# A change to a kernel

A Trainium2 kernel in raw Bass. Each change is traced through the code before it is run; then its result is given, and at the end why.

## The inputs

From the reference program:

~~~python
D_MODEL = 2048
BATCH = 1
SEQ = 256
DEPTH = 2
DEC_BATCH = 8
DEC_SEQ = 8
PAST_LEN = 2048
PAGE_SIZE = 128
N_A_LAYERS = DEPTH // 2
N_B_LAYERS = DEPTH - N_A_LAYERS
CONV_A_WIDTH = 31
FFN_CONV_WIDTH = 3
D_FF = ((8 * D_MODEL // 3 + 255) // 256) * 256
HEAD_DIM = 64
N_HEADS = D_MODEL // HEAD_DIM
N_KV_HEADS = max(1, N_HEADS // 8)
GROUP = N_HEADS // N_KV_HEADS
WINDOW = 128
BLOCK = WINDOW
DN_ALPHA = (2.0 * DEPTH) ** 0.25
DN_BETA = (8.0 * DEPTH) ** -0.25
LN_EPS = 1e-5
NEG_BIG = -1e30
kernel_name = 'yoco_conformer_swa_sink_decoder_step'
_drawn_inputs = setup_inputs
def setup_inputs(seed: int = 0) -> dict:
    key = jax.random.key(seed)
    ks = jax.random.split(key, 32)
    nrm = lambda k, shape, scale: jax.random.normal(k, shape, dtype=jnp.float32) * scale
    D, F, KVW = D_MODEL, D_FF, N_KV_HEADS * HEAD_DIM
    return {
        'x_prompt': nrm(ks[0], (BATCH, SEQ, D), 1.0),
        'x_sample': nrm(ks[1], (DEC_BATCH, DEC_SEQ, D), 1.0),
        'state_conv_a': nrm(ks[2], (N_A_LAYERS, DEC_BATCH, CONV_A_WIDTH - 1, D), 0.5),
        'state_ffn_conv': nrm(ks[3], (DEPTH, DEC_BATCH, FFN_CONV_WIDTH - 1, F), 1.0),
        'cache_k_win': nrm(ks[4], (DEC_BATCH, WINDOW, N_KV_HEADS, HEAD_DIM), 1.0),
        'cache_v_win': nrm(ks[5], (DEC_BATCH, WINDOW, N_KV_HEADS, HEAD_DIM), 1.0),
        'a_w_in': nrm(ks[6], (N_A_LAYERS, D, 2 * D), D ** -0.5),
        'a_b_in': nrm(ks[7], (N_A_LAYERS, 2 * D), 0.02),
        'a_w_dw': nrm(ks[8], (N_A_LAYERS, CONV_A_WIDTH, D), CONV_A_WIDTH ** -0.5),
        'a_b_dw': nrm(ks[9], (N_A_LAYERS, D), 0.02),
        'a_norm_g': 1.0 + nrm(ks[10], (N_A_LAYERS, D), 0.02),
        'a_norm_b': nrm(ks[11], (N_A_LAYERS, D), 0.02),
        'a_w_out': nrm(ks[12], (N_A_LAYERS, D, D), D ** -0.5 * DN_BETA),
        'a_b_out': nrm(ks[13], (N_A_LAYERS, D), 0.02),
        'w_kv': nrm(ks[14], (D, 2 * KVW), D ** -0.5),
        'b_w_q': nrm(ks[15], (N_B_LAYERS, D, N_HEADS * HEAD_DIM), D ** -0.5),
        'b_sinks': nrm(ks[16], (N_B_LAYERS, N_HEADS), 0.5),
        'b_w_o': nrm(ks[17], (N_B_LAYERS, N_HEADS * HEAD_DIM, D), (N_HEADS * HEAD_DIM) ** -0.5 * DN_BETA),
        'f_w_up': nrm(ks[18], (DEPTH, D, 2 * F), D ** -0.5),
        'f_w_dw': nrm(ks[19], (DEPTH, FFN_CONV_WIDTH, F), FFN_CONV_WIDTH ** -0.5),
        'f_b_dw': nrm(ks[20], (DEPTH, F), 0.02),
        'f_w_down': nrm(ks[21], (DEPTH, F, D), F ** -0.5 * DN_BETA),
        'ln_mix_g': 1.0 + nrm(ks[22], (DEPTH, D), 0.02),
        'ln_mix_b': nrm(ks[23], (DEPTH, D), 0.02),
        'ln_ffn_g': 1.0 + nrm(ks[24], (DEPTH, D), 0.02),
        'ln_ffn_b': nrm(ks[25], (DEPTH, D), 0.02),
    }
def setup_inputs(seed=0):
    import zlib
    import numpy as np
    out = dict(_drawn_inputs(seed))
    spreads = {}
    factors = {'a_b_dw': 5.772,
     'a_norm_g': 8.0,
     'a_norm_b': 8.0,
     'a_b_out': 3.623,
     'b_sinks': 4.59,
     'f_b_dw': 8.0}
    for name, (base, spread) in spreads.items():
        noise = np.random.default_rng([zlib.crc32(name.encode()), seed]).standard_normal(out[name].shape)
        drawn = base * np.exp(spread * noise) if base else spread * noise
        out[name] = __import__('jax').numpy.asarray(drawn.astype(out[name].dtype))
    for name, factor in factors.items():
        out[name] = (out[name] * factor).astype(out[name].dtype)
    return out
~~~

## The kernel

This version passes the check below. Parts that the changes do not touch are left out, as marked.

~~~python
from contextlib import ExitStack, nullcontext
from collections import namedtuple
import numpy as np
import concourse.bass as bass
from concourse import mybir
F32 = mybir.dt.float32
F32R = mybir.dt.float32r
ALU = mybir.AluOpType
ACT = mybir.ActivationFunctionType
AXX = mybir.AxisListType.X
P = 128
D = 2048
KD = D // P
SEQ = 256
NB, NQ = 8, 8
NS = NB * NQ
T = SEQ + NS
# ... lines 18 to 25 left out
NSEG = T // SEG
PSEG = SEQ // SEG
SEGW = HIST + SEG
HD = 64
NH = 32
WINDOW = 128
SKEYS = WINDOW + NQ
ALPHA = float((2.0 * LAYERS) ** 0.25)
EPS = 1e-5
QSCALE = float(HD ** -0.5)
BATCHES = [(0, 1), (1, 2), (2, 4), (4, 8), (8, 12), (12, 16)]
NBT = len(BATCHES)
POOL_TAPS = 12
POOL_ADDS = POOL_TAPS - 1
DVE_TAPS = CW - POOL_TAPS
MASKED = 1e35
TX = T + 2
DEFERRED = 7
LATE = [(0, 3), (3, 6), (6, 9), (9, 12), (12, 16)]
NLATE = len(LATE)
MID = [(0, 3), (3, 6), (6, 8), (8, 10), (10, 12), (12, 14), (14, 16)]
GQ = KD // 2
UNITS = 2
ROUNDS = 2 * NB // UNITS
Phase = namedtuple("Phase", "name base groups kt")
def phases():
    out, base = {}, 0
    order = [("w_in", 2 * KD, 8), ("w_out", KD, 8)]
    for l in range(LAYERS):
        if l == 1:
            order += [("w_kv", 4, 8), ("w_q", KD, 8), ("w_o0", KD, 4), ("w_o1", KD, 4)]
        for h in range(2):
            order += [(f"up{l}{h}", 2 * HALF, 8), (f"down{l}{h}", KD, HALF // 2)]
    for name, groups, kt in order:
        out[name] = Phase(name, base, groups, kt)
        base += groups
    return out
PARAMS = [("b_in", (2 * KD, 1)), ("w_dw", (KD, CW)), ("b_dw", (KD, 1)), ("norm_g", (KD, 1)), ("norm_b", (KD, 1)),
          ("b_out", (KD, 1)), ("f_w_dw", (LAYERS * KF, FW)), ("f_b_dw", (LAYERS * KF, 1)),
          ("mix_g", (LAYERS * KD, 1)), ("mix_b", (LAYERS * KD, 1)), ("ffn_g", (LAYERS * KD, 1)),
          ("ffn_b", (LAYERS * KD, 1)), ("sinks", (NH, 1)), ("sinks_s", (2, 1))]
CONSTS = [("ident", (P,)), ("ones_mean", (P,)), ("ones_tile", (P,)), ("dist", (3, P)), ("dist_s", (SKEYS + WINDOW,)),
          ("negslope", (NH, 1)), ("negslope_s", (2, 1)), ("eps", (1,)), ("own_rows", (UNITS,))]
def columns(table):
    at, out = 0, {}
    for name, shape in table:
        n = int(np.prod(shape))
        out[name] = (at, n, shape)
        at += n
    return out, at
def trunk_kernel(nc, io):
    ph = phases()
    pcols, n_params = columns(PARAMS)
    ccols, n_consts = columns(CONSTS)
    with ExitStack() as ctx:
        def sb(name, shape, dt=F32):
            return ctx.enter_context(nc.sbuf_tensor(name, shape, dt))
        def sem(name):
            return ctx.enter_context(nc.semaphore(name))
        def bank(name):
            return ctx.enter_context(nc.psum_tensor(name, [P, 512], F32))
        xr = sb("xr", [P, KD, T])
        xhx = sb("xh", [P, KD, TX], F32R)
        xlx = sb("xl", [P, KD, TX], F32R)
        xh, xl = xhx[:, :, 0:T], xlx[:, :, 0:T]
        CHUNK = HALF // 2 * P
        w_raw = sb("w_raw", [P, 4, CHUNK])
        w_hi = sb("w_hi", [P, 4, CHUNK], F32R)
        w_lo = sb("w_lo", [P, 4, CHUNK], F32R)
        params = sb("params", [P, n_params])
        consts = sb("consts", [P, n_consts])
        work = sb("work", [P, 2, T])
        rows4 = sb("rows4", [P, 4, T])
        acc_sum, acc_sq, shift, rstd = (rows4[:, i, :] for i in range(4))
        probs_t = rows4[:, :, :].rearrange("p a b -> p (a b)")[:, 0:6 * P]
        ffn_in = sb("ffn_in", [P, KF, NB, FW - 1])
        ffn_out = sb("ffn_out", [P, KF, NB + 1, FW - 1])
        gate_s = sb("gate_s", [P, NB, FW - 1 + NQ])
        with nc.sbuf_tensor("conv_y", [P, KD, T], F32) as conv_y, \
                nc.sbuf_tensor("u_pad", [P, HIST + T], F32) as u_pad, \
                nc.sbuf_tensor("u_seg", [P, NSEG, SEGW], F32) as u_seg, \
                nc.sbuf_tensor("hist", [P, KD, NB, HIST], F32) as hist, \
                nc.sbuf_tensor("prods", [P, POOL_TAPS, T], F32) as prods:
            pass
        with nc.sbuf_tensor("k_t", [P, 2, T], F32) as k_t, \
                nc.sbuf_tensor("kc_t", [P, 2, NB, SKEYS], F32) as kc_t, \
                nc.sbuf_tensor("v_c", [P, NB, 4 * HD], F32) as v_c, \
                nc.sbuf_tensor("v_p", [P, 2, 4 * HD], F32) as v_p, \
                nc.sbuf_tensor("v_n", [P, NB // UNITS, 4 * HD], F32) as v_n, \
                nc.sbuf_tensor("qo", [P, KD, T], F32) as qo, \
                nc.sbuf_tensor("q_st", [P, 2, SEQ], F32) as q_st, \
                nc.sbuf_tensor("q_s", [P, 2, NB, 8, NQ], F32) as q_s, \
                nc.sbuf_tensor("probs", [P, 2, 3, P], F32) as probs, \
                nc.sbuf_tensor("smx", [P, 6, 6], F32) as smx, \
                nc.sbuf_tensor("q_shift", [P, T], F32) as q_shift, \
                nc.sbuf_tensor("sinks_raw", [P, NH + 2, 1], F32) as sinks_raw, \
                nc.sbuf_tensor("q_cols", [P, 2], F32) as q_cols, \
                nc.sbuf_tensor("mrow", [P, T], F32) as mrow:
            pass
        with nc.sbuf_tensor("behind_h", [P, DEFERRED, 2, T], F32R), \
                nc.sbuf_tensor("ux", [P, 2, KD, TX], F32R) as ux:
            pass
        h_split = sb("h_split", [P, HALF, 2, T], F32R)
        hh, hl = h_split[:, :, 0, :], h_split[:, :, 1, :]
        uxh, uxl = ux[:, 0, :, :], ux[:, 1, :, :]
        unscaled = {1: (uxh, uxl, "mix", 0), 2: (xhx, xlx, "ffn", 0), 3: (uxh, uxl, "mix", 1)}
        acc = [bank("acc0"), bank("acc1")]
        sc = [bank("sc0"), bank("sc1")]
        pt = [bank("pt0"), bank("pt1")]
        ot = bank("ot")
        st = bank("st")
        def par(name):
            a, n, shape = pcols[name]
            return params[:, a:a + n].rearrange("p (i t) -> p i t", t=shape[1])
        def const(name):
            a, n, shape = ccols[name]
            v = consts[:, a:a + n]
            return v.rearrange("p (i t) -> p i t", t=shape[1]) if len(shape) == 2 else v
        ident, ones_mean, ones_tile = const("ident"), const("ones_mean"), const("ones_tile")
        v_t = work[:, :, :]
        probs_s = [ffn_out[:, :, :, :].rearrange("p a b c -> p (a b c)")[:, b * UNITS * SKEYS:(b + 1) * UNITS * SKEYS]
                   .rearrange("p (u k) -> p u k", u=UNITS) for b in range(2)]
        work_flat = work[:, :, :].rearrange("p a b -> p (a b)")
        s_probs_t, s_probs_tn = work_flat[:, 0:UNITS * P], work_flat[:, UNITS * P:2 * UNITS * P]
        s_negmax, s_rowsum, s_sinkexp = smx[:, 1, 4:6], smx[:, 2, 4:6], smx[:, 3, 4:6]
        s_denom, s_rdenom = smx[:, 4, 4:6], smx[:, 5, 4:6]
        rowmax, negmax = smx[:, 0, :], smx[:, 1, 0:4]
        rowsum, sinkexp = smx[:, 2, 0:4], smx[:, 3, 0:4]
        denom, rdenom = smx[:, 4, 0:4], smx[:, 5, 0:4]
        raw_loaded = [sem(f"raw_loaded{s}") for s in range(4)]
        hi_ready, lo_ready = sem("hi_ready"), sem("lo_ready")
        multiplied = sem("multiplied")
        bank_read = [sem("bank_read0"), sem("bank_read1")]
        x_loaded = [sem(f"x_loaded{b}") for b in range(NBT)]
        tables_loaded = sem("tables_loaded")
        rhs_hi_ready, rhs_ready = sem("rhs_hi_ready"), sem("rhs_ready")
        zero_ready = sem("zero_ready")
        hist_loaded, state_saved, useg_built = sem("hist_loaded"), sem("state_saved"), sem("useg_built")
        prod_ready, parts_joined = sem("prod_ready"), sem("parts_joined")
        products_summed, sum_taken = sem("products_summed"), sem("sum_taken")
        dve_taps, pool_taps, conv0_done = sem("dve_taps"), sem("pool_taps"), sem("conv0_done")
        shift_ready, shift_taken, shifted = sem("shift_ready"), sem("shift_taken"), sem("shifted")
        squared, square_added = sem("squared"), sem("square_added")
        sum_added, sq_added = sem("sum_added"), sem("sq_added")
        mean_taken = sem("mean_taken")
        mean_ready, mean_squared, moments_ready = sem("mean_ready"), sem("mean_squared"), sem("moments_ready")
        var_ready, std_ready, rstd_ready = sem("var_ready"), sem("std_ready"), sem("rstd_ready")
        centered, scaled, applied = sem("centered"), sem("scaled"), sem("applied")
        ffn_in_loaded, ffn_out_saved = sem("ffn_in_loaded"), sem("ffn_out_saved")
        gate_taken, taps_done, gelu_done = sem("gate_taken"), sem("taps_done"), sem("gelu_done")
        h_hi_ready, h_ready = sem("h_hi_ready"), sem("h_ready")
        cache_loaded, kv_saved = sem("cache_loaded"), sem("kv_saved")
        v_transposed, v_taken = sem("v_transposed"), sem("v_taken")
        new_keys_placed, q_ready = sem("new_keys_placed"), sem("q_ready")
        q_shift_ready, sinks_scaled, q_cols_taken = sem("q_shift_ready"), sem("sinks_scaled"), sem("q_cols_taken")
        scores_ready, scores_read, softmax_step = sem("scores_ready"), sem("scores_read"), sem("softmax_step")
        exp_done, probs_turned, probs_taken = sem("exp_done"), sem("probs_turned"), sem("probs_taken")
        out_ready, out_read = sem("out_ready"), sem("out_read")
        s_scores_ready, s_scores_read, s_step = sem("s_scores_ready"), sem("s_scores_read"), sem("s_step")
        s_exp_done, s_turned, s_taken = sem("s_exp_done"), sem("s_turned"), sem("s_taken")
        s_out_ready, s_out_read = sem("s_out_ready"), sem("s_out_read")
        att_hi_ready, att_ready = sem("att_hi_ready"), sem("att_ready")
        last_applied, y_saved = sem("last_applied"), sem("y_saved")
        ux_hi_ready, ux_ready, rows_ready = sem("ux_hi_ready"), sem("ux_ready"), sem("rows_ready")
        fix_step, gate_fixed = sem("fix_step"), sem("gate_fixed")
        mid_fix, mid_scaled, mid_shifted, mid_applied = (sem(f"mid_{n}") for n in ("fix", "scaled", "shifted", "applied"))
        late_scaled, late_shifted = sem("late_scaled"), sem("late_shifted")
        late_applied, late_hi_ready, late_ready = sem("late_applied"), sem("late_hi_ready"), sem("late_ready")
        def chunk(p, ip, par_, j):
            return 2 * p.base + 4 * ip + 2 * par_ + j
        def splits(p, ip, par_, j):
            if p.base == 0 and isinstance(ip, int) and ip == 0:
                return 2 * j + par_ + 1
            return chunk(p, ip, par_, j) + 1
        def group_done(p, ip, par_):
            return chunk(p, ip, par_, 0) + 2
        def bank_count(p, ip):
            return p.base // 2 + ip + 1
        RHS_X, RHS_CONV = 0, NBT
        ATT = [(slice(0, 2), slice(0, SEQ)), (slice(2, GQ), slice(0, SEQ)), (slice(0, GQ), slice(SEQ, T)),
# ... lines 206 to 211 stand in the diff
            return slice(WINDOW * (1 - u), WINDOW * (1 - u) + NQ)
        def own(v):
            return v.rearrange("p a (i u) k -> p a i u k", u=UNITS)
        def s_units(h):
            a, first = h // (ROUNDS // 2), UNITS * (h % (ROUNDS // 2))
            return a, [first + u for u in range(UNITS)]
        def over_tiles(row, n):
            return bass.AP(row.tensor, row.offset, [row.ap[0], [0, n], [1, T]])
        order = list(ph.values())
        after = {a.name: b for a, b in zip(order, order[1:])}
        block = ctx.enter_context(nc.Block())
        @block.sync
        def _(sp):
            def load(p, ip, par_, wait=True, chunks=(0, 1)):
                for j in chunks:
                    slot, n = 2 * par_ + j, p.kt * P
                    if wait:
                        sp.wait_ge(lo_ready, splits(p, ip - 1, par_, j) if p.base == 0 and isinstance(ip, int)
                                   else chunk(p, ip, par_, j) - 3)
                    sp.dma_start(w_raw[:, slot, 0:n], io[p.name][2 * ip + par_, :, j * n:(j + 1) * n]
                                 ).then_inc(raw_loaded[slot], 16)
            for p in order:
                first = 0
                if p.base == 0:
                    def load_x(b):
                        lo, hi = BATCHES[b]
                        sp.dma_start(xr[:, lo:hi, :], io["x"][:, lo:hi, :]).then_inc(x_loaded[b], 16)
                    load(p, 0, 0, wait=False, chunks=(0,))
                    load_x(0)
                    load(p, 0, 1, wait=False, chunks=(0,))
                    for b in range(1, NBT - 2):
                        load_x(b)
                    load(p, 0, 0, wait=False, chunks=(1,))
                    load_x(NBT - 2)
                    load(p, 0, 1, wait=False, chunks=(1,))
                    load_x(NBT - 1)
                    first = 2
                    load(p, 1, 0)
                    sp.dma_start(params[:, :], io["params"]).then_inc(tables_loaded, 16)
                    sp.dma_start(consts[:, :], io["consts"]).then_inc(tables_loaded, 16)
                    sp.dma_start(hist[:, 0, :, :], io["conv_state"][:, 0]).then_inc(hist_loaded, 16)
                    load(p, 1, 1)
                    sp.dma_start(hist[:, 1:KD, :, :], io["conv_state"][:, 1:KD]).then_inc(hist_loaded, 16)
                with sp.Fori(first, p.groups // 2) as ip:
                    load(p, ip, 0)
                    load(p, ip, 1)
            for lo, hi in BATCHES[2:]:
                lo = 0 if lo == 2 else lo
                if hi < KD:
                    sp.wait_ge(applied, KD + hi)
                else:
                    sp.wait_ge(last_applied, hi - lo)
                sp.dma_start(io["y"][:, lo:hi, :], xr[:, lo:hi, :]).then_inc(y_saved, 16)
            sp.wait_ge(y_saved, 16 * (NBT - 2))
        @block.gpsimd
        def _(pool):
            def conv_taps(i):
                for n in range(1, POOL_TAPS):
                    pool.wait_ge(prod_ready, POOL_TAPS * i + n + 1)
                    if n > 1:
                        pool.wait_ge(pool_taps, POOL_ADDS * i + n - 1)
                    pool.tensor_tensor(prods[:, n, :], prods[:, n, :], prods[:, n - 1, :], ALU.add
                                       ).then_inc(pool_taps, 1)
            conv_taps(0)
            pool.dma_start(ffn_in[:, :, :, :], io["ffn_state"][0]).then_inc(ffn_in_loaded, 16)
            pool.dma_start(io["kc_out"], io["k_cache"][:, NQ:WINDOW, :]).then_inc(kv_saved, 16)
            pool.dma_start(io["vc_out"], io["v_cache"][:, NQ:WINDOW, :]).then_inc(kv_saved, 16)
            with pool.Fori(1, KD - 1) as i:
                conv_taps(i)
            pool.wait_ge(h_ready, KF)
            pool.dma_start(io["ffn_state_out"][0], ffn_out[:, :, :, :]).then_inc(ffn_out_saved, 16)
            pool.dma_start(ffn_in[:, :, :, :], io["ffn_state"][1]).then_inc(ffn_in_loaded, 16)
            pool.wait_ge(multiplied, 2 * ph["w_kv"].base)
            for u in range(UNITS):
                pool.dma_start(own(kc_t[:, :, :, :])[:, :, :, u, cached(u)], own(io["k_cache_t"])[:, :, :, u, :]
                               ).then_inc(cache_loaded, 16)
            pool.dma_start(v_c[:, :, :], io["v_cache"].rearrange("n k c -> k n c")).then_inc(cache_loaded, 16)
            pool.wait_ge(bank_read[0], bank_count(ph["w_kv"], 1))
            pool.wait_ge(bank_read[1], bank_count(ph["w_kv"], 1))
# ... lines 291 to 298 left out
        def _(pe):
# ... lines 300 to 306 left out
                    if rhs_wait is not None:
                        pe.wait_ge(rhs_wait[0], rhs_wait[1] + k + 1)
                    wh, wl = w_hi[:, slot, i * P:(i + 1) * P], w_lo[:, slot, i * P:(i + 1) * P]
                    out = acc[par_][:, 0:width]
                    first, last = k == 0, k == 2 * p.kt - 1
                    pe.matmul(out, wh, hi[:, k, 0:width], start=first, stop=False)
                    pe.matmul(out, wh, lo[:, k, 0:width], start=False, stop=False)
                    mm = pe.matmul(out, wl, hi[:, k, 0:width], start=False, stop=last)
                mm.then_inc(multiplied, 1)
            def project_group(p, ip, par_, hi, lo, rhs_wait=None, width=T):
                for j in range(2):
                    project_chunk(p, ip, par_, j, hi, lo, rhs_wait, width)
            def project_first_pair(p, hi, lo, event):
                for par_ in range(2):
                    if p.base:
                        pe.wait_ge(bank_read[par_], bank_count(p, 0) - 1)
                for b, (first, end) in enumerate(BATCHES):
                    pe.wait_ge(rhs_ready, event + b + 1)
                    for par_ in range(2):
                        for k in range(first, end):
                            j, i = k // p.kt, k % p.kt
                            if i == 0:
                                pe.wait_ge(lo_ready, splits(p, 0, par_, j))
                            slot = 2 * par_ + j
                            wh, wl = w_hi[:, slot, i * P:(i + 1) * P], w_lo[:, slot, i * P:(i + 1) * P]
                            out = acc[par_][:, 0:T]
                            pe.matmul(out, wh, hi[:, k, :], start=(k == 0), stop=False)
                            pe.matmul(out, wh, lo[:, k, :], start=False, stop=False)
                            mm = pe.matmul(out, wl, hi[:, k, :], start=False, stop=(k == KD - 1))
                            if i == p.kt - 1:
                                n = {(0, 0): 1, (1, 0): 0, (0, 1): 2, (1, 1): 1}[(par_, j)]
                                if n:
                                    mm.then_inc(multiplied, n)
            def project_pairs(p, hi, lo, last=None, first=1):
                with pe.Fori(first, p.groups // 2 - (last is not None)) as ip:
                    project_group(p, ip, 0, hi, lo)
                    project_group(p, ip, 1, hi, lo)
                if last is not None:
                    ip = p.groups // 2 - 1
                    project_group(p, ip, 0, hi, lo)
                    project_chunk(p, ip, 1, 0, hi, lo)
                    last()
                    project_chunk(p, ip, 1, 1, hi, lo)
            def project(p, hi, lo, rhs_wait):
                project_group(p, 0, 0, hi, lo, rhs_wait)
                project_group(p, 0, 1, hi, lo)
                project_pairs(p, hi, lo)
            def find_shift(p, n):
                pe.wait_ge(bank_read[0], bank_count(p, 0))
                pe.matmul(st[:, 0:T], ones_tile, xr[:, 0, :], start=True, stop=True).then_inc(shift_ready, 1)
            def project_residual(p, hi, lo, n, event=None, rhs_wait=None):
                if event is None:
                    project_group(p, 0, 0, hi, lo, rhs_wait)
                    project_group(p, 0, 1, hi, lo)
                else:
                    project_first_pair(p, hi, lo, event)
                find_shift(p, n)
                def sum_moments():
                    pe.wait_ge(sum_added, (KD - 2) * n)
                    pe.wait_ge(shift_taken, n)
                    pe.matmul(st[:, 0:T], ones_mean, acc_sum, start=True, stop=False)
                    pe.wait_ge(sq_added, (KD - 2) * n)
                    pe.matmul(ot[:, 0:T], ones_mean, acc_sq, start=True, stop=False)
                project_pairs(p, hi, lo, last=sum_moments)
                if n == 4:
                    finish_moments(p, n)
            def finish_moments(p, n):
                pe.wait_ge(bank_read[1], bank_count(p, p.groups // 2 - 1))
                pe.matmul(st[:, 0:T], ones_mean, xr[:, KD - 1, :], start=False, stop=True).then_inc(mean_ready, 1)
                pe.wait_ge(squared, KD * (n + 1))
                pe.matmul(ot[:, 0:T], ones_mean, work[:, 1, :], start=False, stop=True).then_inc(moments_ready, 1)
            p = ph["w_in"]
            def add_moments(i, between=None):
                first, last = isinstance(i, int) and i == 0, isinstance(i, int) and i == KD - 1
                pe.wait_ge(shifted, i + 1)
                mm = pe.matmul(st[:, 0:T], ones_mean, conv_y[:, i, :], start=first, stop=last)
                if last:
                    mm.then_inc(mean_ready, 1)
                if between:
                    between()
# ... lines 387 to 392 stand in the diff
            project_chunk(p, 2, 0, 0, xh, xl)
            pe.wait_ge(tables_loaded, 32)
            pe.wait_ge(conv0_done, 1)
            pe.matmul(pt[1][:, 0:T], ones_tile, conv_y[:, 0, :], start=True, stop=True).then_inc(shift_ready, 1)
            project_chunk(p, 2, 0, 1, xh, xl)
            project_group(p, 2, 1, xh, xl)
            add_moments(0)
            with pe.Fori(3, KD) as ip:
                project_group(p, ip, 0, xh, xl)
                project_group(p, ip, 1, xh, xl)
                add_moments(ip - 2)
            def sum_products():
                for n in range(POOL_TAPS):
                    pe.wait_ge(prod_ready, POOL_TAPS * (KD - 1) + n + 1)
                    pe.matmul(pt[0][:, 0:T], ident, prods[:, n, :], start=(n == 0),
# ... lines 408 to 413 stand in the diff
                    up, down = ph[f"up{l}{h}"], ph[f"down{l}{h}"]
                    if h == 0:
                        project_chunk(up, 0, 0, 0, uxh, uxl, rhs_wait=(ux_ready, KD * 2 * l), width=TX)
                        finish_moments(before, 2 * l + 1)
                        project_chunk(up, 0, 0, 1, uxh, uxl, rhs_wait=(ux_ready, KD * 2 * l), width=TX)
                        project_group(up, 0, 1, uxh, uxl, width=TX)
                        with pe.Fori(1, DEFERRED) as ip:
                            project_group(up, ip, 0, uxh, uxl, width=TX)
                            project_group(up, ip, 1, uxh, uxl, width=TX)
                        pe.wait_ge(late_ready, NLATE * (l + 1))
                        project_pairs(up, xh, xl, first=DEFERRED)
                        project(down, hh, hl, (h_ready, KF * l))
                    else:
                        project(up, xh, xl, None)
                        project_residual(down, hh, hl, 2 * l + 2, rhs_wait=(h_ready, KF * l + HALF))
            ffn(0, ph["w_out"])
            p = ph["w_kv"]
            project_chunk(p, 0, 0, 0, xhx, xlx, rhs_wait=(ux_ready, KD), width=TX)
            finish_moments(ph["down01"], 2)
            project_chunk(p, 0, 0, 1, xhx, xlx, rhs_wait=(ux_ready, KD), width=TX)
            project_group(p, 0, 1, xhx, xlx, width=TX)
            project_group(p, 1, 0, xhx, xlx, width=TX)
            project_group(p, 1, 1, xhx, xlx, width=TX)
            p = ph["w_q"]
            def turn_v():
                pe.wait_ge(bank_read[0], bank_count(ph["w_kv"], 1))
                pe.wait_ge(bank_read[1], bank_count(ph["w_kv"], 1))
                for b in range(2):
                    for a in range(2):
                        pe.transpose(pt[0][:, b * 256 + a * P:b * 256 + (a + 1) * P],
                                     v_t[:, a, b * P:(b + 1) * P], ident)
                rows = UNITS * NQ
                for m in range(NB // UNITS):
                    dst, at = [pt[1], ot][m // 2], (m % 2) * 256
                    for a in range(2):
                        tr = pe.transpose(dst[0:rows, at + a * P:at + (a + 1) * P],
                                          v_t[:, a, SEQ + m * rows:SEQ + (m + 1) * rows], ident)
                tr.then_inc(v_transposed, 1)
            def scores(pair, par_, a, first=False):
                t = 2 * pair + par_
                pe.wait_ge(q_ready, t + 1)
                if not first:
                    pe.wait_ge(scores_read, 2 * t)
                for r in range(2):
                    rows = slice(HD * r, HD * r + HD)
                    pe.matmul(sc[r][:, 0:P], q_st[rows, par_, 0:P], k_t[rows, a, 0:P], start=True, stop=True)
                    pe.matmul(sc[r][:, P:3 * P], q_st[rows, par_, P:2 * P], k_t[rows, a, 0:2 * P],
                              start=True, stop=True).then_inc(scores_ready, 1)
            def turn_probs(pair, par_, first=False):
                t = 2 * pair + par_
                if first:
                    pe.wait_ge(v_taken, 1)
                pe.wait_ge(softmax_step, 10 * t + 10)
                for r in range(2):
                    for c in range(3):
                        tr = pe.transpose(pt[r][:, c * P:(c + 1) * P], probs[:, r, c, :], ident)
                tr.then_inc(probs_turned, 1)
            def weigh_values(pair, par_, a, first=False):
                t = 2 * pair + par_
                pe.wait_ge(probs_taken, t + 1)
                if not first:
                    pe.wait_ge(out_read, t)
                rows = [slice(HD * r, HD * r + HD) for r in range(2)]
                head = [slice((2 * a + r) * HD, (2 * a + r + 1) * HD) for r in range(2)]
                for r in range(2):
                    pe.matmul(ot[rows[r], 0:2 * P], v_p[:, 0, head[r]], probs_t[:, 3 * r * P:(3 * r + 2) * P],
                              start=True, stop=False)
                for r in range(2):
                    mm = pe.matmul(ot[rows[r], P:2 * P], v_p[:, 1, head[r]], probs_t[:, (3 * r + 2) * P:(3 * r + 3) * P],
                                   start=False, stop=True)
                mm.then_inc(out_ready, 1)
            def sample_scores(h):
                a, batch = s_units(h)
                bank = s_bank(h)
                if h % (ROUNDS // 2) == 0:
                    for par_ in range(2):
                        pe.wait_ge(bank_read[par_], bank_count(ph["w_q"], (a + 1) * KD // 4 - 1))
                if h == 0:
                    pe.wait_ge(cache_loaded, 48)
                    pe.wait_ge(new_keys_placed, UNITS)
# ... lines 494 to 587 left out
        def _(act):
# ... lines 589 to 618 left out
            def unscaled_hi(n, k):
                hi, _, name, l = unscaled[n]
                act.activation(hi[:, k, 0:T], xr[:, k, :], ACT.Identity, scale=par(name + "_g")[:, k + KD * l, :]
                               ).then_inc(ux_hi_ready, 1)
            def unscaled_columns(n):
                hi, _, name, l = unscaled[n]
# ... lines 625 to 650 left out
            act.wait_ge(zero_ready, 2)
# ... lines 652 to 666 left out
            act.wait_ge(zero_ready, 1)
# ... lines 668 to 671 left out
            def glu(i, end, first=False):
# ... lines 673 to 679 left out
                if not first:
                    act.wait_ge(dve_taps, DVE_TAPS * i)
                    act.wait_ge(prod_ready, POOL_TAPS * i)
# ... lines 683 to 692 left out
                for n in range(POOL_TAPS):
                    tap = DVE_TAPS + n
                    if not first and n < POOL_TAPS - 1:
# ... lines 696 to 698 left out
                    act.activation(prods[:, n, :].rearrange("p (s q) -> p s q", q=SEG), u_seg[:, :, tap:tap + SEG],
# ... lines 700 to 712 left out
            act.wait_ge(products_summed, POOL_TAPS)
            act.wait_ge(shifted, KD - 1)
            act.copy(prods[:, POOL_TAPS - 1, :], pt[0][:, 0:T]).then_inc(sum_taken, 1)
# ... lines 716 to 819 left out
            def take_probs(pair, par_):
# ... lines 821 to 824 left out
                act.copy(probs_t[:, 0:3 * P], pt[0][:, 0:3 * P])
                act.copy(probs_t[:, 3 * P:6 * P], pt[1][:, 0:3 * P]).then_inc(probs_taken, 1)
# ... lines 827 to 856 left out
            def find_q_shift(ip, par_):
# ... lines 858 to 861 left out
                act.activation(q_shift[:, :], mrow[:, :], ACT.Identity, bias=q_cols[:, 1:2], scale=q_cols[:, 0:1]
# ... lines 863 to 889 left out
            act.copy(v_p[:, :, :], pt[0][:, :].rearrange("p (b c) -> p b c", b=2))
            new = slice(0, UNITS * NQ)
            for d, src in enumerate([pt[1], ot]):
# ... lines 893 to 939 left out
        def _(dve):
# ... lines 941 to 964 left out
            def find_rstd(n):
# ... lines 966 to 971 left out
                dve.scalar_tensor_tensor(mrow[:, :] if n == 2 else shift, shift, -1.0, rstd, ALU.mult, ALU.mult
# ... lines 973 to 977 left out
                dve.scalar_tensor_tensor(lo[:, k, 0:T], xr[:, k, :], par(name + "_g")[:, k + KD * l, :],
                                         hi[:, k, 0:T].bitcast(F32), ALU.mult, ALU.subtract).then_inc(ux_ready, 1)
            def unscaled_columns(n):
                hi, lo, name, l = unscaled[n]
                for c, which in enumerate(("_g", "_b")):
                    dve.wait_ge(ux_hi_ready, (KD + 2) * (n - 1) + c + 1)
                    dve.tensor_tensor(lo[:, :, T + c:T + c + 1], par(name + which)[:, KD * l:KD * (l + 1), :],
                                      hi[:, :, T + c:T + c + 1], ALU.subtract)
            def late_rows(l, s):
                lo, hi = LATE[s]
                dve.tensor_tensor(xr[:, lo:hi, :], xr[:, lo:hi, :], over_tiles(rstd, hi - lo), ALU.mult
                                  ).then_inc(late_scaled, 1)
                dve.wait_ge(late_scaled, NLATE * l + s + 1)
                dve.tensor_tensor(xr[:, lo:hi, :], xr[:, lo:hi, :], over_tiles(shift, hi - lo), ALU.add
                                  ).then_inc(late_shifted, 1)
            def late_lo(l, s):
                lo, hi = LATE[s]
                dve.wait_ge(late_hi_ready, NLATE * l + s + 1)
                dve.tensor_tensor(xl[:, lo:hi, :], xr[:, lo:hi, :], xh[:, lo:hi, :], ALU.subtract
                                  ).then_inc(late_ready, 1)
            def fix_gate(l, i):
                steps = 4 * (DEFERRED * l + i)
                if KF * l + i:
                    dve.wait_ge(h_ready, KF * l + i)
                dve.tensor_tensor(work[:, 1, :], acc[0][:, 0:T], rstd, ALU.mult).then_inc(fix_step, 1)
                dve.wait_ge(fix_step, steps + 1)
                dve.scalar_tensor_tensor(acc[0][:, 0:T], shift, acc[0][:, T:T + 1], work[:, 1, :], ALU.mult, ALU.add
                                         ).then_inc(fix_step, 1)
                dve.wait_ge(fix_step, steps + 2)
                dve.tensor_scalar(acc[0][:, 0:T], acc[0][:, 0:T], acc[0][:, T + 1:T + 2], None, ALU.add
                                  ).then_inc(gate_fixed, 1)
            def fix_value(l, i):
                steps = 4 * (DEFERRED * l + i)
                dve.tensor_tensor(work[:, 1, :], acc[1][:, 0:T], rstd, ALU.mult).then_inc(fix_step, 1)
                dve.wait_ge(fix_step, steps + 3)
                dve.scalar_tensor_tensor(acc[1][:, 0:T], shift, acc[1][:, T:T + 1], work[:, 1, :], ALU.mult, ALU.add
                                         ).then_inc(fix_step, 1)
                dve.wait_ge(fix_step, steps + 4)
            def norm(n, src, nxt, rhs):
                m = n // 4
                def center(bt):
                    lo, hi = BATCHES[bt]
                    dve.tensor_tensor(src[:, lo:hi, :], src[:, lo:hi, :], over_tiles(shift, hi - lo),
                                      ALU.subtract).then_inc(centered, 1)
                dve.wait_ge(mean_taken, n + 1)
                center(0)
                dve.wait_ge(moments_ready, n + 1)
                dve.wait_ge(mean_squared, n + 1)
                dve.tensor_tensor(rstd, ot[:, 0:T], work[:, 0, :], ALU.subtract).then_inc(var_ready, 1)
                center(1)
                center(2)
                dve.wait_ge(std_ready, n + 1)
                dve.reciprocal(rstd, rstd).then_inc(rstd_ready, 1)
                dve.wait_ge(rstd_ready, n + 1)
                def scale(bt):
                    lo, hi = BATCHES[bt]
                    dve.wait_ge(centered, NBT * m + bt + 1)
                    dve.tensor_tensor(src[:, lo:hi, :], src[:, lo:hi, :], over_tiles(rstd, hi - lo),
                                      ALU.mult).then_inc(scaled, 1)
                def lo_part(bt):
                    if rhs is not None:
                        rhs_lo(rhs, bt, src)
                scale(0)
                scale(1)
                lo_part(0)
                scale(2)
                lo_part(1)
                for bt in range(3, NBT):
                    center(bt)
                    scale(bt)
                    if bt == 4 and nxt:
                        split_lo(nxt, 0, 1, chunks=(1,))
                    lo_part(bt - 1)
                lo_part(NBT - 1)
                if rhs is None:
                    lo, hi = BATCHES[-1]
                    dve.wait_ge(scaled, NBT * (m + 1))
                    for k in range(lo, hi):
                        at = k + KD * (LAYERS - 1)
                        dve.tensor_scalar(src[:, k, :], src[:, k, :], par("ffn_g")[:, at, :], par("ffn_b")[:, at, :],
# ... lines 1058 to 1063 stand in the diff
                if bt == 0:
                    split_lo(ph["w_in"], 0, 1, chunks=(0,))
                if bt == 3:
                    split_lo(ph["w_in"], 0, 0, chunks=(1,))
                if bt == 4:
                    split_lo(ph["w_in"], 0, 1, chunks=(1,))
            split_lo(ph["w_in"], 1, 0, chunks=(0,))
            dve.wait_ge(tables_loaded, 32)
            p = ph["w_in"]
            def gate(i):
                dve.wait_ge(bank_read[0], bank_count(p, i))
                dve.wait_ge(multiplied, group_done(p, i, 1))
                dve.scalar_tensor_tensor(u_pad[:, HIST:HIST + T], acc[1][:, 0:T], par("b_in")[:, i, :], work[:, 0, :],
                                         ALU.add, ALU.mult).then_inc(bank_read[1], 1)
            def conv_taps(i, first=False):
                dve.wait_ge(useg_built, i + 1)
                sums = [b[:, 0:T].rearrange("p (s q) -> p s q", q=SEG) for b in sc]
                w = par("w_dw")[:, i, :]
                steps = DVE_TAPS * i
                dve.tensor_scalar(sums[0], u_seg[:, :, 0:SEG], w[:, 0:1], par("b_dw")[:, i, :], ALU.mult, ALU.add
                                  ).then_inc(dve_taps, 1)
                if first:
                    dve.tensor_scalar(sums[1], u_seg[:, :, 1:1 + SEG], w[:, 1:2], None, ALU.mult).then_inc(dve_taps, 1)
                else:
                    dve.wait_ge(shifted, i)
                    tile_mean = pt[1][:, 0:T].rearrange("p (s q) -> p s q", q=SEG)
                    dve.scalar_tensor_tensor(sums[1], u_seg[:, :, 1:1 + SEG], w[:, 1:2], tile_mean,
                                             ALU.mult, ALU.subtract).then_inc(dve_taps, 1)
                for tap in range(2, DVE_TAPS):
                    dst = sums[tap % 2]
                    dve.wait_ge(dve_taps, steps + tap - 1)
                    dve.scalar_tensor_tensor(dst, u_seg[:, :, tap:tap + SEG], w[:, tap:tap + 1], dst,
                                             ALU.mult, ALU.add).then_inc(dve_taps, 1)
            def conv(i, end):
                split_next(p, i, 0, end)
                gate(i)
                if not end:
                    split_next(p, i, 1, end)
                join(i - 1)
                conv_taps(i)
            def join(i, done=shifted):
                dve.wait_ge(dve_taps, DVE_TAPS * (i + 1))
                if isinstance(i, int) and i == KD - 1:
                    dve.wait_ge(sum_taken, 1)
                else:
                    dve.wait_ge(pool_taps, POOL_ADDS * (i + 1))
                dve.tensor_tensor(conv_y[:, i, :], sc[0][:, 0:T], prods[:, POOL_TAPS - 1, :], ALU.add
                                  ).then_inc(parts_joined, 1)
                dve.wait_ge(parts_joined, i + 1)
                dve.tensor_tensor(conv_y[:, i, :], sc[1][:, 0:T], conv_y[:, i, :], ALU.add).then_inc(done, 1)
            split_next(p, 0, 0, False, chunks=(1,))
            gate(0)
            split_next(p, 0, 1, False)
            conv_taps(0, first=True)
            split_next(p, 1, 0, False)
            gate(1)
            join(0, conv0_done)
            split_next(p, 1, 1, False)
            dve.wait_ge(shift_ready, 1)
            dve.tensor_tensor(conv_y[:, 0, :], conv_y[:, 0, :], pt[1][:, 0:T], ALU.subtract).then_inc(shifted, 1)
            conv_taps(1)
            pairs(p, conv, first=2)
            join(KD - 1)
            split_next(p, KD - 1, 1, True, chunks=(0,))
            norm(0, conv_y, after[p.name], RHS_CONV)
            def add_projection(p, ip, par_, scale):
                k = 2 * ip + par_
                dve.wait_ge(multiplied, group_done(p, ip, par_))
                dve.scalar_tensor_tensor(xr[:, k, :], xr[:, k, :], scale, acc[par_][:, 0:T],
                                         ALU.mult, ALU.add).then_inc(bank_read[par_], 1)
            def residual(p, scale, n, side_by_side=True):
                late = n in unscaled
                if side_by_side:
                    split_next(p, 0, 0, False, chunks=(0,))
                add_projection(p, 0, 0, scale)
                split_next(p, 0, 0, False, chunks=(1,) if side_by_side else (0, 1))
                add_projection(p, 0, 1, scale)
                split_next(p, 0, 1, False)
                dve.wait_ge(shift_ready, n + 1)
# ... lines 1143 to 1255 left out
            def fix_bank(par_, steps):
                dve.tensor_tensor(acc[par_][:, 0:T], acc[par_][:, 0:T], rstd, ALU.mult).then_inc(mid_fix, 1)
                dve.wait_ge(mid_fix, steps + 1)
                dve.scalar_tensor_tensor(acc[par_][:, 0:T], mrow[:, :], acc[par_][:, T:T + 1], acc[par_][:, 0:T],
                                         ALU.mult, ALU.add).then_inc(mid_fix, 1)
                dve.wait_ge(mid_fix, steps + 2)
            def mid_rows(s):
# ... lines 1263 to 1266 left out
                dve.tensor_tensor(xr[:, lo:hi, :], xr[:, lo:hi, :], over_tiles(mrow[:, :], hi - lo), ALU.add
# ... lines 1268 to 1470 left out
    before = np.where(col >= row, WINDOW + row - col, MASKED)
# ... lines 1472 to 1547 left out
~~~

## The check

Each version is built for the chip and then run in the instruction-level simulator with its race detector on. The run must end, and the outputs must be finite and agree with the reference within bounds. A version can fail by a data race, a semaphore race, a deadlock, NaN or inf, wrong values, a read of memory that it has not written, or a refusal by the build. The simulator fills memory that was never written with NaN and refuses most reads of bytes that still belong to an earlier tile. The race detector takes semaphore waits and drains, with what follows from them, as order. Queue order serves between TensorE's matmuls and transposes, except in the row-tile case below; on another engine it does not order a compute instruction's write after an earlier compute instruction's read, whatever the distance. It also counts as data races, when nothing orders them, two engines on one PSUM bank and 32-partition quadrant, reads included; two matmuls from different row tiles of one tiling mode into one bank and quadrant; and two Pool instructions in which different Q7 cores both read or both write the same 16 partitions, the cores being counted from each operand's start partition. A wait on an engine's compute instruction covers its earlier compute instructions. Most reads of SBUF or PSUM bytes last written under another tensor's name are refused, padding included.

## Change 1, to the kernel above

~~~diff
--- before.py
+++ after.py
@@ -206,6 +206,7 @@
                (slice(GQ, KD), slice(0, T))]
         def s_bank(h):
             return sc[0] if h > ROUNDS // 2 and h % 2 else st
+        zeros = mrow[:, :]
         def cached(u):
             return slice(NQ * u, NQ * u + WINDOW)
         def new_keys(u):
@@ -387,6 +388,11 @@
                 pe.wait_ge(squared, i + 1)
                 pe.matmul(ot[:, 0:T], ones_mean, work[:, 1, :], start=first, stop=last).then_inc(
                     moments_ready if last else square_added, 1)
+            def keep_warm(n):
+                pe.wait_ge(zero_ready, 3)
+                for _ in range(n):
+                    pe.matmul(pt[1][:, 0:T], zeros[:, 0:P], zeros, start=True, stop=True)
+            keep_warm(5)
             project_first_pair(p, xh, xl, RHS_X)
             project_group(p, 1, 0, xh, xl)
             project_group(p, 1, 1, xh, xl)
@@ -408,6 +414,7 @@
                               stop=(n == POOL_TAPS - 1)).then_inc(products_summed, 1)
             add_moments(KD - 2, between=sum_products)
             add_moments(KD - 1)
+            keep_warm(9)
             project_residual(ph["w_out"], xh, xl, 1, event=RHS_CONV)
             def ffn(l, before):
                 for h in range(2):
@@ -1058,6 +1065,7 @@
                                           ALU.mult, ALU.add).then_inc(last_applied, 1)
             dve.memset(u_pad[:, 0:HIST], 0.0).then_inc(zero_ready, 1)
             dve.memset(shift, 0.0).then_inc(zero_ready, 1)
+            dve.memset(zeros, 0.0).then_inc(zero_ready, 1)
             split_lo(ph["w_in"], 0, 0, chunks=(0,))
             for bt in range(NBT):
                 rhs_lo(RHS_X, bt, xr)
~~~

### Trace

1. The hunks in order.
- Hunk 1: `zeros = mrow[:, :]`, an F32 view [128, 320] of `mrow`. No new allocation.
- Hunk 2: `keep_warm(n)` waits `zero_ready` >= 3, then issues n matmuls into `pt[1][:, 0:T]` with `zeros` as both operands. `keep_warm(5)` opens the PE stream.
- Hunk 3: `keep_warm(9)` runs between `add_moments(KD - 1)` and the w_out projection.
- Hunk 4: DVE memsets `zeros`, raising `zero_ready` from 2 to 3.

2. Placement of `mrow`. The first two `with nc.sbuf_tensor` groups end in `pass`, so each is freed before the next is taken and they start at the same base. Bytes per partition before `mrow` with T = 320:
- `k_t` 2560, `kc_t` 2·8·136·4 = 8704, `v_c` 8192, `v_p` 2048, `v_n` 4096, `qo` 20480: sum 46080.
- `q_st` 2048, `q_s` 4096, `probs` 3072, `smx` 144, `q_shift` 1280, `sinks_raw` 136, `q_cols` 8: sum 10784.
- `mrow` therefore covers about 56864 to 58144; padding small tensors to 32 bytes moves it by 64.

3. The conv group over the same base. `HIST` and `SEG` are in left-out lines; the 31-tap width gives HIST 30, and separate 8-token sample segments suggest SEG 8.
- `conv_y` 20480, `u_pad` 1400, `u_seg` 40·38·4 = 6080, `hist` 16·8·30·4 = 15360: sum 43320.
- `prods` is 12·1280 = 15360, covering 43320 to 58680.
- `prods[:, 10]` covers 56120 to 57400 and `prods[:, 11]` 57400 to 58680. `mrow` lies across both. A smaller segment, SEG 4, would move `prods` to 48120–63480, which still contains `mrow`. Small padding does not separate them either.

4. Are the operands legal? Stationary `zeros[:, 0:P]` is [128, 128], moving `zeros` is [128, 320], both F32 in SBUF. The output is 1280 bytes in one 2 KiB bank, with `start=True, stop=True`. This closes without a fault.

5. Is the first `keep_warm(5)` initialized? DVE's memset comes before its first weight split and carries the third increment. PE waits for 3, so these reads find zeros written under `mrow`'s name. Can the wait hang? The three memsets precede any DVE wait on a matmul shown in this startup path, so no cycle is visible.

6. Can ACT overwrite these bytes as `prods` during the first five reads? The conv products depend on the gated u, and `gate(0)` waits `multiplied` for a group. That matmul follows the five on PE, and TensorE completes matmuls in program order. `useg_built` itself is in left-out lines, but the product data descends from this gate. The read-before-write order closes through `multiplied`.

7. Do the old `zero_ready` waits, `act.wait_ge(zero_ready, 2)` and `act.wait_ge(zero_ready, 1)`, change meaning? DVE still increments in the order `u_pad`, `shift`, `zeros`; the values 1 and 2 still belong to the first two memsets. No other increment is shown. This closes.

8. Is `pt[1]` free for the nine matmuls? Its last printed conv reader is `conv_taps(15)` through `tile_mean`. `join(15)` waits `dve_taps` >= 19·16 = 304 and its final add brings `shifted` to 16. `add_moments(15)` waits `shifted` >= 16, so PE starts the nine afterwards. For the first five, later PE writes to `pt[1]` have queue order. The bank use closes on the printed lines.

9. What do the nine reads find in `zeros`? The only added memset is at startup. Afterwards ACT writes `prods[:, n, :]` for n = 0..11 on each tile: tile 0, a middle tile such as 7, and tile 15. Pool also writes `prods[:, 10]` and `prods[:, 11]` through `conv_taps(i)` for tiles 0 to 14. On tile 15 ACT writes all products, and `act.copy(prods[:, POOL_TAPS - 1, :], pt[0][:, 0:T])` fills row 11 with the sum.

10. Does anything restore `mrow` before the nine? `find_rstd` writes `mrow` only for n == 2, long after n = 0. `keep_warm(9)` waits `zero_ready` >= 3, already satisfied since startup. So it reads bytes last written as `prods`. Order is not missing: `sum_taken`, `join(15)` and `shifted` = 16 put the writes before the read. The tensor identity is wrong, and such a read is refused.

11. Would the value otherwise matter? The results in `pt[1]` are dummy products, and later users begin with their own write, so nonzero data need not change outputs. That does not rescue the read.

12. The startup warm-up holds. The second call meets memory belonging to `prods` on every schedule. No earlier race or deadlock was found in the printed lines. The forecast is a refused read of another tensor's data at `keep_warm(9)`.

Verdict before the run: it reads memory that it has not written, or goes out of bounds (chance of passing: 4 in 100).

### Result

The version read memory that it had not written, or went out of bounds.

~~~text
RuntimeError: Attempt to read data for sbuf tensor mrow (id: 37) accessed memory that's potentially conflicting with
  - prods (line 108, 
~~~

## Trying a fix

Steps 9 and 10 found it: "mrow (id: 37)" is the memory behind `zeros`, and `prods` is the conflicting tensor; the message is cut after "line 108,". `keep_warm(9)` needs initialized operands whose bytes were last written under their own tensor's name. The loaded `consts` supplies them without new space or a write.

~~~diff
--- before.py
+++ after.py
@@ -389,8 +389,8 @@
                 pe.matmul(ot[:, 0:T], ones_mean, work[:, 1, :], start=first, stop=last).then_inc(
                     moments_ready if last else square_added, 1)
-            def keep_warm(n):
+            def keep_warm(n, weights=zeros[:, 0:P], moving=zeros):
                 pe.wait_ge(zero_ready, 3)
                 for _ in range(n):
-                    pe.matmul(pt[1][:, 0:T], zeros[:, 0:P], zeros, start=True, stop=True)
+                    pe.matmul(pt[1][:, 0:T], weights, moving, start=True, stop=True)
             keep_warm(5)
             project_first_pair(p, xh, xl, RHS_X)
@@ -415,5 +415,5 @@
             add_moments(KD - 2, between=sum_products)
             add_moments(KD - 1)
-            keep_warm(9)
+            keep_warm(9, ident, consts[:, 0:T])
             project_residual(ph["w_out"], xh, xl, 1, event=RHS_CONV)
             def ffn(l, before):
~~~

PE has already waited for `tables_loaded` to reach 32, and columns 0 to 319 of `consts` hold `ident`, `ones_mean` and half of `ones_tile`, before the large values of `dist`. The nine matmuls keep their count, width and bank. No allocation or semaphore count changes. The five startup reads still use `mrow` after its memset. The remaining risk is a left-out early writer over those bytes, or a left-out late reader of `pt[1]`; both seem unlikely. Chance of passing: 88 in 100.

The patched version passed the check.

The run confirms that nine warm-up matmuls on `ident` and `consts[:, 0:T]` pass, with both calls and their matmul counts kept; the patched version was not run on a chip. The patch cures the fault, since the second call no longer reads the overlaid bytes. It gives up zero operands there: that call now multiplies nonzero table data. `keep_warm(5)` still borrows `mrow`, and passes because its fill and its five reads precede the products.

## Why change 1 failed

The rule that decides the case comes from the check: most reads of bytes last written under another tensor's name are refused, these matmuls' included, even where waits order the write before the read. Before the change, no printed line read `mrow` during the conv. Its printed writer, `find_rstd`, fills it only for n == 2, after the last product.

On a chip (not run) the nine matmuls would multiply stale conv data. Waits order those reads after the writes. The result goes to `pt[1]`, whose last conv reader has finished and whose later users in the printed code write before they read. Outputs would be unaffected, so only the checker objects.

The trace in hindsight. The forecast of the trace was right. Step 10 decided it, resting on the placement in steps 2 and 3 and the writers in step 9. The byte sums recount: 46080 plus 10784 is 56864, and 43320 plus 15360 is 58680. The tap total 19·16 = 304 and 16 increments of `shifted` also hold. Step 3 inferred `HIST` and `SEG`, which are set in left-out lines, but tested segment 4 as well, and the message confirms the overlap. Step 6 rested on the link from `gate(0)` to ACT's first product, which is in left-out lines; DVE's wait on `useg_built` is printed, and its increment is left out. The pass of the patched version, which keeps both warm-up calls and the third memset, settles for the checker the doubts on `zero_ready`, on `pt[1]` and on the startup reads of `zeros`.

To carry over. When a change borrows a tensor from one closed allocation group as a constant, add up the byte ranges of the groups sharing its base, and check that no tensor whose bytes overlap the borrowed ones is written between the one-time fill and the last read.
